# A change to a kernel

A Trainium2 kernel in raw Bass. Each change is traced through the code before it is run; then its result is given, and at the end why.

## The inputs

From the reference program:

~~~python
D_MODEL = 2048
BATCH = 1
SEQ = 256
DEPTH = 1
DEC_BATCH = 8
DEC_SEQ = 1
PAST_LEN = 2048
PAGE_SIZE = 128
MIX_WIDTH = D_MODEL
RW_WIDTH = MIX_WIDTH // 2
RW_HEAD = 64
RW_HEADS = RW_WIDTH // RW_HEAD
RW_LORA_W = 64
RW_LORA_A = 64
RW_LORA_G = 160
RW_COLS = 3 * RW_WIDTH + RW_LORA_W + RW_LORA_A + RW_LORA_G
RW_SPLITS = (RW_WIDTH, 2 * RW_WIDTH, 3 * RW_WIDTH, 3 * RW_WIDTH + RW_LORA_W, 3 * RW_WIDTH + RW_LORA_W + RW_LORA_A)
RW_LNX_EPS = 64e-5
NSA_WIDTH = MIX_WIDTH - RW_WIDTH
NSA_DK = 64
NSA_HEADS = NSA_WIDTH // NSA_DK
NSA_KV_HEADS = 4
NSA_GROUP = NSA_HEADS // NSA_KV_HEADS
NSA_KV = NSA_KV_HEADS * NSA_DK
CMP_STRIDE = 16
CMP_BLOCK = 2 * CMP_STRIDE
CMP_HID = 128
SLC_BLOCK = 64
SLC_RATIO = SLC_BLOCK // CMP_STRIDE
N_SEL = 16
WINDOW = 512
NSA_QBLK = 64
NSA_SPLITS = tuple(NSA_WIDTH + i * NSA_KV for i in range(7))
NSA_COLS = NSA_WIDTH + 6 * NSA_KV + 3 * NSA_HEADS
IN_COLS = RW_COLS + NSA_COLS
MEM_TOKENS = 256
X_HEADS = 4
X_HEAD_DIM = 128
~~~

The reference program's inputs, by name, type and shape:

~~~text
x_prompt: float32 [1, 256, 2048]
x_sample: float32 [8, 1, 2048]
mem_prompt: float32 [1, 256, 2048]
state_rwkv_shift: float32 [8, 3360]
state_rwkv_wkv: float32 [8, 16, 64, 64]
cache_cmp_k: float32 [160, 128, 4, 64]
cache_cmp_v: float32 [160, 128, 4, 64]
cache_slc_k: float32 [160, 128, 4, 64]
cache_slc_v: float32 [160, 128, 4, 64]
cache_win_k: float32 [8, 512, 4, 64]
cache_win_v: float32 [8, 512, 4, 64]
cache_mem_k: float32 [8, 256, 4, 128]
cache_mem_v: float32 [8, 256, 4, 128]
page_table: int32 [8, 16]
norm_mix_g: float32 [2048]
w_in: float32 [2048, 5968]
rw_mu: float32 [3360]
rw_w0: float32 [1024]
rw_w2: float32 [64, 1024]
rw_a0: float32 [1024]
rw_a2: float32 [64, 1024]
rw_g2: float32 [160, 1024]
rw_k_k: float32 [1024]
rw_k_a: float32 [1024]
rw_r_k: float32 [16, 64]
rw_lnx_g: float32 [1024]
rw_lnx_b: float32 [1024]
cmp_w1: float32 [2, 32, 64, 128]
cmp_b1: float32 [2, 128]
cmp_w2: float32 [2, 128, 64]
nsa_norm_g: float32 [1024]
w_out: float32 [2048, 2048]
norm_x_g: float32 [2048]
mem_norm_g: float32 [2048]
xq: float32 [2048, 512]
xk: float32 [2048, 512]
xv: float32 [2048, 512]
xo: float32 [512, 2048]
norm_ffn_g: float32 [2048]
peer_wq: float32 [2048, 2048]
peer_sub_keys: float32 [8, 2, 128, 128]
peer_u: float32 [16384, 2048]
peer_v: float32 [16384, 2048]
norm_f_g: float32 [2048]
~~~

## The kernel

This version passes the check below. Parts that the changes do not touch are left out, as marked.

~~~python
from contextlib import ExitStack
import numpy as np
import concourse.bass as bass
from concourse import mybir
ALU = mybir.AluOpType
ACT = mybir.ActivationFunctionType
AX = mybir.AxisListType.X
F32 = mybir.dt.float32
U32 = mybir.dt.uint32
I32 = mybir.dt.int32
BF16 = mybir.dt.bfloat16
ds = bass.DynSlice
P = 128
D = 2048
KC = D // P
TP, TS = 256, 8
T = TP + TS
RWC = 27
C_R, C_K, C_V, C_WA, C_G = 0, 8, 16, 24, 25
C_Q, C_KC, C_VC, C_KS, C_VS, C_KW, C_VW, C_GL = 27, 35, 37, 39, 41, 43, 45, 47
NCH = 48
CH = 32
NB = TP // CH
NCB = TP // 16 - 1
N_PHYS = 160
PG = 16
NCS = 127
NBLK = 33
RING = 4
# ... lines 30 to 50 left out
    def put(name, v, rows=P):
# ... lines 52 to 56 left out
    same = p // CH == f // CH
# ... lines 58 to 81 left out
        def sb(st, name, shape, dt=F32):
            names[0] += 1
            return st.enter_context(nc.sbuf_tensor(f"{name}_{names[0]}", shape, dt))
        def sem(name):
            names[0] += 1
            return top.enter_context(nc.semaphore(f"{name}_{names[0]}"))
        ps = top.enter_context(nc.psum_tensor("ps", [P, 8, 512], F32))
        con = sb(top, "con", [P, NCON])
        vec = sb(top, "vec", [P, NVEC])
        def cst(name, rows=P):
            a, n = CON[name]
            return con[0:rows, a:a + n]
# ... lines 94 to 96 left out
        ident, ones, bones = cst("ident"), cst("ones"), cst("bones")
        dve_step, act_step, pool_step = sem("dve_step"), sem("act_step"), sem("pool_step")
        steps = {"dve": 0, "act": 0, "pool": 0}
        def link(eng, ins):
            steps["dve"] += 1
            ins.then_inc(dve_step, 1)
            eng.wait_ge(dve_step, steps["dve"])
# ... lines 104 to 222 left out
        g.sb = sb
        g.sem = sem
        g.ps = ps
        g.cst = cst
        g.vcol = vcol
        g.ident = ident
        g.ones = ones
        g.bones = bones
        g.link = link
# ... lines 232 to 253 left out
                uT = sb(s3, "uT", [P, NCH, T])
# ... lines 255 to 270 left out
            wv = sb(st, "wv", [P, KC, 512])
# ... lines 272 to 294 left out
    nc, d, ps = g.nc, g.d, g.ps
# ... lines 296 to 324 left out
    nc, ps = g.nc, g.ps
# ... lines 326 to 340 left out
    nc, d, ps, sb, sem, link, alink = g.nc, g.d, g.ps, g.sb, g.sem, g.link, g.alink
    ident, vcol, cst = g.ident, g.vcol, g.cst
# ... lines 343 to 460 left out
def rwkv_prompt(g, uT, kp, b_, sg, tmp, rt, y):
    nc, d, ps, sb, sem, link, alink = g.nc, g.d, g.ps, g.sb, g.sem, g.link, g.alink
    ident, cst = g.ident, g.cst
    r, kk, v = uT[:, 0:8, 0:TP], uT[:, 8:16, 0:TP], uT[:, 16:24, :]
    bt, kt = b_[:, :, 0:TP], kp[:, :, 0:TP]
    with ExitStack() as st:
        pc = sb(st, "pc", [P, NB, 8])
        state = sb(st, "state", [P, NB + 1, 8, 64])
# ... lines 469 to 471 left out
        with nc.Block() as block:
            @block.vector
            def _(dve):
# ... lines 475 to 484 left out
                dve.tensor_tensor(kt, e, kt, ALU.mult).then_inc(s_x, 1)
# ... lines 486 to 489 left out
            def _(act):
                act.wait_ge(s_cum, 1)
                act.activation(e, cum, ACT.Exp, scale=DECAY).then_inc(s_e, 1)
                act.wait_ge(s_x, 1)
                act.activation(e, cum, ACT.Exp, scale=-DECAY).then_inc(s_e, 1)
                act.wait_ge(s_x, 2)
                act.activation(e, t2, ACT.Exp, scale=DECAY).then_inc(s_e, 1)
# ... lines 497 to 499 left out
        with nc.Block() as block:
# ... lines 501 to 512 left out
            def _(dve):
                for m in range(8):
                    dve.wait_ge(s_mm, m + 1)
                    dve.tensor_tensor(y[:, m, 0:TP], ps[:, m % 4, 0:TP], y[:, m, 0:TP], ALU.add).then_inc(s_used, 1)
        g.loads([(d["o_pwkv"], state[:, NB, :, :])])
def rwkv_tile(g, tile, uT, bt, kt, v, pc, state, qT, y, spare):
    nc, ps, sb, sem, link = g.nc, g.ps, g.sb, g.sem, g.link
    ident, cst = g.ident, g.cst
    tok = slice(tile * P, (tile + 1) * P)
    tri = cst("tri")
    with ExitStack() as st:
        rows4 = sb(st, "rows4", [P, 4, 8, P])
        w = sb(st, "w", [P, 16, P])
        at = sb(st, "at", [P, 4, 8, 64])
        s_tr, s_cp = sem("rows_turned"), sem("rows_copied")
        with nc.Block() as block:
            @block.tensor
            def _(pe):
                for m in range(8):
                    if m >= 4:
                        pe.wait_ge(s_cp, m - 3)
                    for n, src in enumerate((uT[:, 8 + m, tok], bt[:, m, tok], kt[:, m, tok], v[:, m, tok])):
                        mm = pe.transpose(ps[:, m % 4, n * P:(n + 1) * P], src, ident)
                    mm.then_inc(s_tr, 1)
            @block.vector
            def _(dve):
                for m in range(8):
                    dve.wait_ge(s_tr, m + 1)
                    dve.tensor_copy(rows4[:, :, m, :], ps[:, m % 4, :].rearrange("p (n c) -> p n c", n=4)
                                    ).then_inc(s_cp, 1)
# ... lines 543 to 555 left out
        with nc.Block() as block:
            @block.tensor
            def _(pe):
                def step(n, grp, B, b0):
                    heads = heads_of(grp)
                    if n == 0:
                        for i, (m, h) in enumerate(heads):
                            rows = slice(64 * h, 64 * h + 64)
                            arm = uT[rows, m:m + 9:8, tok]
                            half = slice(256 * (i % 2), 256 * (i % 2) + 256)
# ... lines 566 to 603 left out
                    else:
                        for i, (m, h) in enumerate(heads):
                            rows = slice(64 * h, 64 * h + 64)
                            for c in range(4):
                                tk = slice(CH * c, CH * c + CH)
# ... lines 609 to 621 left out
            def _(dve):
                def answer(n, grp, B, b0, count):
                    def wide(x):
                        return x.rearrange("p i t -> p (i t)")
                    if n == 0:
                        strict = tri[:, 0:P].unsqueeze(1).broadcast_to([P, 2, P])
                        incl = tri[:, P:2 * P].unsqueeze(1).broadcast_to([P, 2, P])
                        for i2 in range(2):
# ... lines 630 to 635 left out
                            last = dve.tensor_tensor(B["rk"][:, 0, two, :], bankk[:, :, 0, :], incl, ALU.mult)
                    elif n == 1:
# ... lines 638 to 641 left out
                        last = dve.tensor_copy(wide(B["nv"][:, 0, :, :]), ps[:, b0 + 1, 0:256])
                    elif n < 10:
                        q = (n - 2) // 2
                        a, b = q % 2, (q + 1) % 2
                        if n % 2 == 0:
                            if q < 3:
                                dve.tensor_copy(wide(B["xs"][:, b, :, :]), ps[:, b0 + 1, :])
                            last = dve.tensor_copy(wide(B["ms"][:, b, :, :]), ps[:, b0, :])
                        else:
                            dve.wait_ge(s_v, count - 1)
                            last = dve.tensor_tensor(wide(B["rs"][:, b, :, :]), ps[:, b0 + 2, :],
                                                     wide(B["rs"][:, a, :, :]), ALU.add)
                    elif n == 10:
                        last = dve.tensor_copy(wide(w[:, 4 * grp:4 * grp + 4, :]), ps[:, b0 + 3, :])
                    elif n == 11:
                        m2 = slice(2 * grp, 2 * grp + 2)
                        dve.tensor_tensor(qT[:, m2, tok], ps[:, b0, 0:256].rearrange("p (m t) -> p m t", m=2),
                                          uT[:, m2, tok], ALU.add)
                        last = dve.tensor_copy(y[:, m2, tok], ps[:, b0 + 1, 0:256].rearrange("p (m t) -> p m t", m=2))
                    else:
                        m2 = slice(2 * grp, 2 * grp + 2)
                        for h in range(2):
                            rows = slice(64 * h, 64 * h + 64)
                            eye = ident[rows, rows].unsqueeze(1).broadcast_to([64, 2, 64])
                            for c in range(4):
                                last = dve.tensor_tensor(at[rows, c, m2, :], ps[rows, b0 + c, 0:P].rearrange(
                                    "p (m j) -> p m j", m=2), eye, ALU.add)
                    last.then_inc(s_v, 1)
                count = 0
                for two in range(2):
                    for n in range(STEPS):
                        for k in range(2):
                            dve.wait_ge(s_pe, count + 1)
                            answer(n, 2 * two + k, bufs[k], 4 * k, count)
                            count += 1
        s_st, s_ev = sem("state_mm"), sem("state_new")
# ... lines 678 to 705 stand in the diff
    ident = g.ident
    with ExitStack() as st:
        S = sb(st, "S", [P, 64, 64])
        big = sb(st, "big", [P, 64, 64])
        vs = sb(st, "vs", [P, 6, 64])
        packed = sb(st, "packed", [P, 6, TS, 8])
        sa = sb(st, "sa", [P, 64])
        yr = sb(st, "yr", [P, 64])
        s_in, s_pk, s_tr, s_cp, s_y, s_yt, s_out = (sem(n) for n in (
            "st_in", "packed", "turned", "rows", "y_rows", "y_turned", "st_out"))
        with nc.Block() as block:
            @block.sync
            def _(sp):
                sp.dma_start(S[:, :, :].rearrange("p i j -> p (i j)"), d["wkv"]).then_inc(s_in, 16)
                sp.wait_ge(s_y, 1)
                sp.dma_start(d["o_swkv"], S[:, :, :].rearrange("p i j -> p (i j)")).then_inc(s_out, 16)
                sp.wait_ge(s_out, 16)
            @block.tensor
            def _(pe):
# ... lines 725 to 731 left out
                mm.then_inc(s_tr, 1)
# ... lines 733 to 738 left out
            def _(dve):
# ... lines 740 to 743 left out
                dve.wait_ge(s_tr, 1)
                dve.tensor_copy(vs[:, :, :].rearrange("p n c -> p (n c)"), ps[:, 0, 0:384]).then_inc(s_cp, 1)
                dve.wait_ge(s_cp, 2)
# ... lines 747 to 759 left out
                dve.tensor_reduce(yr[:, :], big[:, :, :], AX, ALU.add).then_inc(s_y, 1)
# ... lines 761 to 764 left out
            def _(act):
                act.wait_ge(s_cp, 1)
                act.activation(vs[:, 5, :], vs[:, 5, :], ACT.Exp, scale=DECAY).then_inc(s_cp, 1)
def nsa_prompt(g, uT, cat):
    nc, d, ps, sb, sem, link = g.nc, g.d, g.ps, g.sb, g.sem, g.link
    ident, cst, vcol = g.ident, g.cst, g.vcol
    with ExitStack() as st:
        vnat = sb(st, "vnat", [P, 2, 2, 256])
        gates = sb(st, "gates", [P, 2, 48])
        kcb = sb(st, "kcb", [P, 2, NCB])
        vcb = sb(st, "vcb", [NCB, 4, 64])
        with ExitStack() as s1:
# ... lines 777 to 779 left out
            s_in, s_sg, s_mm, s_cp, s_h = (sem(n) for n in ("np_in", "np_gates", "np_mm", "np_copied", "np_hid"))
            with nc.Block() as block:
# ... lines 782 to 819 left out
                def _(act):
                    act.activation(uT[0:48, C_GL, :], uT[0:48, C_GL, :], ACT.Sigmoid).then_inc(s_sg, 1)
                    for kv in range(2):
                        act.wait_ge(s_mm, 4 + kv)
                        for h in range(2):
                            act.activation(hid[:, kv, h, :, :],
                                           ps[:, 3 + 2 * kv + h, 0:2 * NCB].rearrange("p (a c) -> p a c", a=2),
                                           ACT.Gelu_apprx_tanh, bias=vcol("b1", kv)).then_inc(s_h, 1)
                @block.vector
                def _(dve):
                    for n in range(2):
                        dve.wait_ge(s_mm, n + 1)
                        dve.tensor_copy(vnat[:, n, :, :].rearrange("p t c -> p (t c)"), ps[:, n, :])
                    dve.wait_ge(s_mm, 3)
                    dve.tensor_copy(gates[:, :, :].rearrange("p t c -> p (t c)"), ps[:, 2, 0:96])
                    dve.wait_ge(s_mm, 6)
# ... lines 836 to 843 stand in the diff
        s_pad, s_sc, s_m, s_nm, s_ex, s_p, s_tr, s_pt, s_pv, s_o = (sem(n) for n in (
            "padded", "scores", "masked", "maxima", "exps", "weights", "turned", "turned_copied", "products", "taken"))
        with nc.Block() as block:
            @block.tensor
            def _(pe):
# ... lines 849 to 867 stand in the diff
                    pair = u // 2
                    if h == 0 and pair >= 2:
                        pe.wait_ge(s_o, pair - 1)
                    kc = (2 * p + h) * 64
# ... lines 872 to 884 stand in the diff
                pv(N - 1)
            @block.vector
# ... lines 887 to 911 stand in the diff
                    dst = gates_p[:, t, :].rearrange("p (h n) -> p h n", n=3)
                    dve.tensor_copy(dst[:, :, 0:2], src[:, :, 1:3])
                    dve.tensor_scalar(dst[:, :, 2], src[:, :, 0], cst("cvalid")[:, t:t + 1], None, ALU.mult)
                link(dve, dve.memset(S[:, :, 2, :], NEG))
                for u in range(N + 1):
                    if u < N:
                        first(u)
                    if u >= 1:
                        second(u - 1)
# ... lines 921 to 937 stand in the diff
                    act.activation(cat[:, 8 + 4 * p + gq, t * P:(t + 1) * P], ps[:, 6 + pair % 2, 0:P],
                                   ACT.Copy).then_inc(s_o, 1)
                for u in range(N + 2):
                    if u < N:
                        exps(u)
                    if 1 <= u <= N:
                        copy(u - 1)
                    if u >= 3 and u % 2 == 1:
                        take((u - 3) // 2)
def nsa_sample(g, uT, cat):
    nc, d, ps, sb, sem, link, alink = g.nc, g.d, g.ps, g.sb, g.sem, g.link, g.alink
    ident, ones, cst, vcol = g.ident, g.ones, g.cst, g.vcol
    PW = 2 * P
    with ExitStack() as st:
        free = uT[:, 0:RWC, :].rearrange("p c t -> p (c t)")
        Q = free[:, 0:16 * P]
        vcb = sb(st, "vcb", [P, 8, 256])
# ... lines 955 to 986 left out
        with ExitStack() as s1:
# ... lines 988 to 993 left out
            kcb = sb(s1, "kcb", [P, 2, NCS])
# ... lines 995 to 998 left out
            with nc.Block() as block:
                @block.sync
                def _(sp):
                    sp.dma_start(w1[:, :, :, :], d["cmp_w1"]).then_inc(s_in, 16)
                    sp.dma_start(w2[:, :, :], d["cmp_w2"]).then_inc(s_in, 16)
                    for b in range(TS):
                        if b >= 2:
                            sp.wait_ge(s_done, b - 1)
                        with sp.Fori(0, PG) as j:
                            page = sp.value_load(ptab[0:1, ds(j + b * PG, 1)], min_val=0, max_val=N_PHYS - 1)
# ... lines 1009 to 1012 left out
                def _(pe):
                    pe.wait_ge(s_in, 32)
                    for b in range(TS):
                        pe.wait_ge(s_pg[b % 2], 16 * PG * (b // 2 + 1))
# ... lines 1017 to 1054 left out
                def _(act):
                    for m in range(2 * TS):
                        act.wait_ge(s_lh, 2 * m + 1)
                        act.activation(lo[:, :], ps[:, 5, :], ACT.Copy).then_inc(s_lo, 1)
                        act.wait_ge(s_hs, m + 1)
                        act.activation(hid[:, :, :], hs[:, :, :], ACT.Gelu_apprx_tanh, bias=vcol("b1", m % 2)
                                       ).then_inc(s_hid, 1)
                @block.vector
                def _(dve):
                    for m in range(2 * TS):
                        dve.wait_ge(s_lh, 2 * m + 2)
                        dve.wait_ge(s_lo, m + 1)
                        dve.tensor_tensor(hs[:, :, :], ps[:, 6, :].rearrange("p (k c) -> p k c", k=4)[:, :, 1:P],
                                          lo[:, :].rearrange("p (k c) -> p k c", k=4)[:, :, 0:NCS], ALU.add
                                          ).then_inc(s_hs, 1)
                        dve.wait_ge(s_cb, m + 1)
                        if m % 2 == 0:
                            if m >= 2:
                                dve.wait_ge(s_c, m // 2)
                            dve.tensor_copy(kcb[:, :, :], ps[:, 7, 0:256].rearrange("p (a c) -> p a c", a=2)[:, :, 0:NCS]
                                            ).then_inc(s_cbc, 1)
                        else:
# ... lines 1077 to 1088 stand in the diff
            with nc.Block() as block:
# ... lines 1090 to 1101 stand in the diff
                    dve.tensor_copy(wk[:, :, :, 0], uT[:, C_KW:C_KW + 2, TP:T].rearrange("p a b -> p b a")
                                    ).then_inc(s_new, 1)
                @block.tensor
                def _(pe):
                    pe.wait_ge(s_new, 1)
                    for b in range(TS):
                        for p in range(2):
                            pe.matmul(ps[:, 5, :], q_of(p, b), wk[:, b, p, :],
                                      start=(b == 0 and p == 0), stop=(b == TS - 1 and p == 1))
                            pe.matmul(ps[:, 6, 0:1], q_of(p, b), uT[:, C_KS + p, TP + b:TP + b + 1],
                                      start=(b == 0 and p == 0), stop=(b == TS - 1 and p == 1))
        A_W, A_C, A_N, A_E = 2048, 2560, 2560 + NCS, 2560 + P
        W = sb(st, "W", [P, A_E])
        pT = sb(st, "pT", [P, 21, P])
        nm, sm, gr = (sb(st, n, [P, 3]) for n in ("nm", "sm", "gr"))
        with ExitStack() as s1:
            imp = sb(s1, "imp", [32, 4 * NBLK + 4])
            ims = sb(s1, "ims", [32, NBLK])
            wk2 = sb(s1, "wk2", [32, NBLK])
# ... lines 1121 to 1123 left out
            with nc.Block() as block:
                @block.vector
                def _(dve):
                    link(dve, dve.tensor_copy(W[:, A_C:A_C + NCS], ps[:, 4, 0:NCS]))
                    link(dve, dve.tensor_reduce(nm[:, 0:1], W[:, A_C:A_C + NCS], AX, ALU.max))
                    dve.tensor_scalar(nm[:, 0:1], nm[:, 0:1], -0.125, None, ALU.mult).then_inc(s_v, 1)
# ... lines 1130 to 1159 left out
                    dve.tensor_scalar(nm[:, 1:3], nm[:, 1:3], -0.125, None, ALU.mult).then_inc(s_v, 1)
# ... lines 1161 to 1169 left out
                def _(act):
                    act.wait_ge(s_v, 1)
                    act.activation(W[:, A_C:A_N], W[:, A_C:A_N], ACT.Exp, scale=0.125, bias=nm[:, 0:1],
                                   accum_out=sm[:, 0:1]).then_inc(s_a, 1)
                    act.wait_ge(s_v, 4)
                    act.activation(W[:, 0:A_W], W[:, 0:A_W], ACT.Exp, scale=0.125, bias=nm[:, 1:2],
                                   accum_out=sm[:, 1:2])
                    act.activation(W[:, A_N:A_E], W[:, A_N:A_E], ACT.Exp, scale=0.125, bias=nm[:, 1:2])
                    act.activation(W[:, A_W:A_C], W[:, A_W:A_C], ACT.Exp, scale=0.125, bias=nm[:, 2:3],
                                   accum_out=sm[:, 2:3]).then_inc(s_a, 1)
                @block.tensor
                def _(pe):
                    pe.wait_ge(s_v, 2)
                    pe.matmul(ps[0:32, 7, 0:NCS], cst("gsum"), W[:, A_C:A_N], start=True, stop=True).then_inc(s_p, 1)
                    pe.wait_ge(s_v, 3)
                    pe.matmul(ps[:, 7, P:P + NBLK], cst("gexp", 32), wk2[:, :], start=True, stop=True).then_inc(s_p, 1)
        with ExitStack() as s1:
            wv = sb(s1, "wv", [P, TS, 4, PW])
            diag = sb(s1, "diag", [P, 2, P])
# ... lines 1189 to 1194 stand in the diff
                @block.sync
# ... lines 1196 to 1209 stand in the diff
                    for n in range(2):
                        pe.matmul(ps[:, 6, n * P:(n + 1) * P], ones, diag[:, n, :], start=True, stop=True)
                    for n in range(21):
                        if n % 4 == 0 and n >= 8:
                            pe.wait_ge(s_cp, n // 4 - 1)
                        w = P if n < 20 else NCS
                        mm = pe.transpose(ps[0:w, (n // 4) % 2, (n % 4) * P:(n % 4 + 1) * P], W[:, n * P:n * P + w], ident)
                        if n % 4 == 3 or n == 20:
# ... lines 1218 to 1236 stand in the diff
                    link(dve, dve.tensor_scalar(diag[:, 1, :], ident, W[:, A_W:A_W + 1], None, ALU.mult))
                    dve.memset(W[:, A_W:A_W + 1], 0.0).then_inc(s_d, 1)
                    for n in range(6):
# ... lines 1240 to 1256 stand in the diff
                            src = o[rows, 64 * p:64 * p + 64].rearrange("q (b k e) -> q k e b", b=8, k=2)[:, h]
                            dve.tensor_copy(cat[rows, 8 + 4 * p:12 + 4 * p, TP:T], src)
def cross(g, memk, memv, xT, ring):
    nc, d, ps, sb, sem, link = g.nc, g.d, g.ps, g.sb, g.sem, g.link
    ident, cst = g.ident, g.cst
    SC = float(P) ** -0.5
    with ExitStack() as st:
        qx = sb(st, "qx", [P, 4, T])
        ox = sb(st, "ox", [P, 4, T])
        wo = sb(st, "wo", [P, 4, D])
        ck = sb(st, "ck", [P, TS, 4, TP])
        cv = sb(st, "cv", [P, TS, 2, 512])
# ... lines 1269 to 1279 left out
        S = sb(st, "S", [P, 9, TP])
        pT = sb(st, "pT", [P, 9, 2, P])
        mx, nm, sm, rs = (sb(st, n, [P, 9]) for n in ("mx", "nm", "sm", "rs"))
        s_q, s_sc, s_nm, s_ex, s_p, s_tr, s_cp, s_pv, s_o = (sem(n) for n in (
            "x_q", "x_scores", "x_max", "x_exp", "x_weights", "x_turned", "x_copied", "x_products", "x_taken"))
        with nc.Block() as block:
            @block.tensor
            def _(pe):
                for u in range(8):
                    h, t = u // 2, u % 2
                    pe.matmul(ps[:, u // 2, t * TP:(t + 1) * TP], qx[:, h, t * P:(t + 1) * P], memk[:, h, :],
                              start=True, stop=True).then_inc(s_sc, 1)
# ... lines 1292 to 1296 left out
                mm.then_inc(s_sc, 1)
                for u in range(9):
                    r = P if u < 8 else 32
                    pe.wait_ge(s_p, u + 1)
                    if u >= 2:
                        pe.wait_ge(s_cp, u - 1)
                    for m in range(2):
                        mm = pe.transpose(ps[:, 5 + u % 2, m * P:m * P + r], S[0:r, u, m * P:(m + 1) * P], ident[0:r, 0:r])
                    mm.then_inc(s_tr, 1)
                for u in range(8):
                    h = u // 2
                    pe.wait_ge(s_cp, u + 1)
                    if u >= 4:
                        pe.wait_ge(s_o, u - 3)
# ... lines 1311 to 1313 left out
                    mm.then_inc(s_pv, 1)
                pe.wait_ge(s_cp, 9)
# ... lines 1316 to 1320 left out
                mm.then_inc(s_pv, 1)
            @block.vector
            def _(dve):
# ... lines 1324 to 1326 left out
                for u in range(9):
                    r = P if u < 8 else 32
                    src = ps[0:r, u // 2, (u % 2) * TP:(u % 2 + 1) * TP]
                    dve.wait_ge(s_sc, min(2 * (u // 2) + 2, 9))
                    link(dve, dve.tensor_reduce(mx[0:r, u:u + 1], src, AX, ALU.max))
                    dve.tensor_scalar(nm[0:r, u:u + 1], mx[0:r, u:u + 1], -SC, None, ALU.mult).then_inc(s_nm, 1)
                for u in range(9):
# ... lines 1334 to 1336 left out
                    dve.tensor_scalar(S[0:r, u, :], S[0:r, u, :], rs[0:r, u:u + 1], None, ALU.mult).then_inc(s_p, 1)
                for u in range(9):
                    r = P if u < 8 else 32
                    dve.wait_ge(s_tr, u + 1)
                    dve.tensor_copy(pT[:, u, :, 0:r], ps[:, 5 + u % 2, 0:TP].rearrange("p (m t) -> p m t", m=2)[:, :, 0:r]
                                    ).then_inc(s_cp, 1)
                for u in range(8):
                    dve.wait_ge(s_pv, u + 1)
                    dve.tensor_copy(ox[:, u // 2, (u % 2) * P:(u % 2 + 1) * P], ps[:, u % 4, 0:P]).then_inc(s_o, 1)
                dve.wait_ge(s_pv, 9)
# ... lines 1347 to 1349 left out
            def _(act):
                for u in range(9):
                    r = P if u < 8 else 32
                    act.wait_ge(s_nm, min(2 * (u // 2) + 2, 9))
                    act.activation(S[0:r, u, :], ps[0:r, u // 2, (u % 2) * TP:(u % 2 + 1) * TP], ACT.Exp, scale=SC,
                                   bias=nm[0:r, u:u + 1], accum_out=sm[0:r, u:u + 1]).then_inc(s_ex, 1)
        s_mm, s_add = sem("xo_products"), sem("xo_added")
        with nc.Block() as block:
# ... lines 1358 to 1367 left out
            def _(dve):
                for m in range(KC):
                    dve.wait_ge(s_mm, m + 1)
                    dve.tensor_tensor(xT[:, m, :], ps[:, m % 4, 0:T], xT[:, m, :], ALU.add).then_inc(s_add, 1)
def peer(g, xT, ring):
    nc, d, ps, sb, sem, link = g.nc, g.d, g.ps, g.sb, g.sem, g.link
    s_keys, s_res = g.sem("keys_in"), g.sem("residual_out")
    with ExitStack() as st:
        jT, gT = (sb(st, n, [P, T]) for n in ("jT", "gT"))
        rows = sb(st, "rows", [P, T], U32)
        chosen_i = sb(st, "chosen_i", [P, 3, P], BF16)
        H = sb(st, "H", [P, 2, T, P // 2])
# ... lines 1380 to 1394 left out
def activate(g, hf, H, q, keys, spare, s_keys, jT, gT, rows, chosen_i, ring):
    nc, d, ps, sb, sem, link = g.nc, g.d, g.ps, g.sb, g.sem, g.link
    ident, cst = g.ident, g.cst
    landed, used, drained = g.landed, g.used, g.drained
    r0, N = g.rounds[0], P // RING
    g.rounds[0] += N
    LOW = -3e38
    PER = 4
    assert 3 * PER * RING <= P // 2
    with ExitStack() as st:
# ... lines 1405 to 1420 left out
        s_mm, s_cp, s_v, s_e, s_r, s_tr, s_ct = (sem(n) for n in (
            "key_scores", "scores_copied", "shifted", "exps", "choices", "choices_turned", "choices_copied"))
        parts = [(0, P), (P, P), (TP, TS)]
        with nc.Block() as block:
# ... lines 1425 to 1433 left out
            def _(pe):
# ... lines 1435 to 1444 left out
                for t, (a, n) in enumerate(parts):
# ... lines 1446 to 1455 left out
                    mm.then_inc(s_tr, 1)
                rounds(3 * PER, N)
            @block.scalar
            def _(act):
                def rounds(a, b, half=0):
                    with act.Fori(a, b) as i:
                        for k in range(RING):
                            act.wait_ge(used[k], i + (r0 + 1))
                            to = H[:, half, :, ds(i * RING + (k - half * (P // 2)), 1)].rearrange("p t j -> p (t j)")
                            act.activation(to, ps[:, k, 0:T], ACT.Gelu_apprx_tanh).then_inc(drained[k], 1)
                for t, (a, n) in enumerate(parts):
# ... lines 1467 to 1469 left out
                    for c in range(4):
                        ins = act.activation(s[0:n, 4 * c:4 * c + 4, :].rearrange("p a k -> p (a k)"), ps[0:n, 4 + c, :],
                                             ACT.Copy)
                    ins.then_inc(s_cp, 1)
                    rounds(PER * t, PER * t + PER - 1)
                    act.wait_ge(s_v, t + 1)
                    act.activation(res[0:n, 2, :], res[0:n, 2, :], ACT.Exp).then_inc(s_e, 1)
# ... lines 1477 to 1481 left out
            def _(dve):
                def top16(n, x, y, vals, idx, count):
                    for c in range(count):
                        last = dve.max(vals[0:n, c, 0:8], x[0:n, c, :])
                    link(dve, last)
                    for c in range(count):
                        dve.max_index(idx[0:n, c, 0:8], vals[0:n, c, 0:8], x[0:n, c, :])
                        last = dve.match_replace(y[0:n, c, :], vals[0:n, c, 0:8], x[0:n, c, :], LOW)
                    link(dve, last)
                    for c in range(count):
                        last = dve.max(vals[0:n, c, 8:16], y[0:n, c, :])
# ... lines 1493 to 1496 left out
                for t, (a, n) in enumerate(parts):
                    dve.wait_ge(s_cp, t + 1)
# ... lines 1499 to 1506 left out
                    dve.tensor_tensor(res[0:n, 2, :].rearrange("p (h k) -> p h k", k=16), cv[0:n, :, :],
                                      cv[0:n, :, 0:1].broadcast_to([n, 8, 16]), ALU.subtract).then_inc(s_v, 1)
# ... lines 1509 to 1524 left out
                    dve.tensor_tensor(ex, ex, z[0:n, :].unsqueeze(2).broadcast_to([n, 8, 16]), ALU.mult).then_inc(s_r, 1)
# ... lines 1526 to 1538 left out
def combine(g, jT, gT, rows, chosen_i, H, xT, ring):
    nc, d, ps, sb, sem, link = g.nc, g.d, g.ps, g.sb, g.sem, g.link
    cst = g.cst
# ... lines 1542 to 1546 left out
    F = [low[:, KC * T:KC * T + D], high[:, 0:D], high[:, D:2 * D]]
# ... lines 1548 to 1555 left out
    N = len(groups)
# ... lines 1557 to 1706 left out
    wide = np.zeros((D, NCH * P), w.dtype)
# ... lines 1708 to 1770 left out
~~~

## The check

Each version is built for the chip and then run in the instruction-level simulator with its race detector on. The run must end, and the outputs must be finite and agree with the reference within bounds. A version can fail by a data race, a semaphore race, a deadlock, NaN or inf, wrong values, a read of memory that it has not written, or a refusal by the build. The simulator fills memory that was never written with NaN and refuses most reads of bytes that still belong to an earlier tile.

## Change 1, to the kernel above

~~~diff
--- before.py
+++ after.py
@@ -678,28 +678,35 @@
         with nc.Block() as block:
             @block.tensor
             def _(pe):
+                for m in range(8):
+                    for h in range(2):
+                        rows = slice(64 * h, 64 * h + 64)
+                        for c in range(4):
+                            tk = slice(CH * c, CH * c + CH)
+                            pe.matmul(ps[rows, c, m * 64:m * 64 + 64], rows4[tk, 1, m, 64 * h:64 * h + 64],
+                                      w[tk, 4 * (m // 2) + 2 * h + m % 2, 64:P], start=(m == 0), stop=False,
+                                      tile_position=(CH * c, 64 * h), skip_group_check=True)
+                        for c in range(4):
+                            tk = slice(CH * c, CH * c + CH)
+                            pe.matmul(ps[rows, c, m * 64:m * 64 + 64], rows4[tk, 2, m, 64 * h:64 * h + 64],
+                                      rows4[tk, 3, m, 64 * h:64 * h + 64], start=False, stop=False,
+                                      tile_position=(CH * c, 64 * h), skip_group_check=True)
                 for c in range(4):
-                    tk = slice(CH * c, CH * c + CH)
                     if c >= 1:
                         pe.wait_ge(s_ev, c)
                     for m in range(8):
                         for h in range(2):
                             rows = slice(64 * h, 64 * h + 64)
-                            out = ps[rows, c % 2, m * 64:m * 64 + 64]
-                            pos = (CH * c, 64 * h)
-                            pe.matmul(out, rows4[tk, 1, m, 64 * h:64 * h + 64], w[tk, 4 * (m // 2) + 2 * h + m % 2, 64:P],
-                                      start=True, stop=False, tile_position=pos)
-                            pe.matmul(out, rows4[tk, 2, m, 64 * h:64 * h + 64], rows4[tk, 3, m, 64 * h:64 * h + 64],
-                                      start=False, stop=False, tile_position=pos)
-                            mm = pe.matmul(out, at[rows, c, m, :], state[rows, 4 * tile + c, m, :],
-                                           start=False, stop=True)
+                            mm = pe.matmul(ps[rows, c, m * 64:m * 64 + 64], at[rows, c, m, :],
+                                           state[rows, 4 * tile + c, m, :], start=False, stop=(m == 7),
+                                           skip_group_check=True)
                     mm.then_inc(s_st, 1)
             @block.vector
             def _(dve):
                 for c in range(4):
                     dve.wait_ge(s_st, c + 1)
                     n = 4 * tile + c
-                    dve.tensor_tensor(state[:, n + 1, :, :], ps[:, c % 2, :].rearrange("p (m j) -> p m j", m=8),
+                    dve.tensor_tensor(state[:, n + 1, :, :], ps[:, c, :].rearrange("p (m j) -> p m j", m=8),
                                       pc[:, n, :].unsqueeze(2).broadcast_to([P, 8, 64]), ALU.mult).then_inc(s_ev, 1)
 def rwkv_sample(g, r, v, kk, kp, b_, sg, y):
     nc, d, ps, sb, sem, link = g.nc, g.d, g.ps, g.sb, g.sem, g.link
@@ -836,8 +843,8 @@
                     dve.tensor_copy(kcb[:, :, :].rearrange("p a c -> p (a c)"), ps[:, 7, 0:2 * NCB])
                     dve.tensor_copy(vcb[:, :, :].rearrange("p a c -> p (a c)"), ps[0:NCB, 7, 64:320])
         gates_p = sb(st, "gates_p", [P, 2, 48])
-        S = sb(st, "S", [P, 2, 3, TP])
-        mx, nm, sm, gr = (sb(st, n, [P, 2, 3]) for n in ("mx", "nm", "sm", "gr"))
+        S = sb(st, "S", [P, 3, 3, TP])
+        mx, nm, sm, gr = (sb(st, n, [P, 3, 3]) for n in ("mx", "nm", "sm", "gr"))
         pT = sb(st, "pT", [P, 2, 5, P])
         units = [(p, gq, t, h) for p in range(2) for gq in range(4) for t in range(2) for h in range(2)]
         N = len(units)
@@ -849,19 +856,23 @@
                 def scores(u):
                     p, gq, t, h = units[u]
                     rows = slice(64 * h, 64 * h + 64)
+                    w = (t + 1) * P
                     q = uT[rows, C_Q + 4 * p + gq, t * P:(t + 1) * P]
                     if u >= 2:
                         pe.wait_ge(s_m, u - 1)
-                    pe.matmul(ps[:, h, 0:TP], q, uT[rows, C_KS + p, 0:TP], start=True, stop=True)
-                    pe.matmul(ps[:, h, TP:2 * TP], q, uT[rows, C_KW + p, 0:TP], start=True, stop=True)
-                    pe.matmul(ps[:, 2 + h, 0:NCB], q, kcb[rows, p, :], start=True, stop=True).then_inc(s_sc, 1)
+                    pe.matmul(ps[:, h, 0:w], q, uT[rows, C_KS + p, 0:w], start=True, stop=True)
+                    pe.matmul(ps[:, h, TP:TP + w], q, uT[rows, C_KW + p, 0:w], start=True, stop=True)
+                    pe.matmul(ps[:, 2, h * 64:h * 64 + NCB], q, kcb[rows, p, :], start=True, stop=True).then_inc(s_sc, 1)
                 def turn(u):
+                    t = units[u][2]
                     pe.wait_ge(s_p, u + 1)
-                    if u >= 1:
-                        pe.wait_ge(s_pt, u)
-                    for n in range(4):
-                        pe.transpose(ps[:, 4, n * P:(n + 1) * P], S[:, u % 2, n // 2, (n % 2) * P:(n % 2 + 1) * P], ident)
-                    pe.transpose(ps[0:NCB, 5, 0:P], S[:, u % 2, 2, 0:NCB], ident).then_inc(s_tr, 1)
+                    if u >= 2:
+                        pe.wait_ge(s_pt, u - 1)
+                    for n in range(2):
+                        for kt in range(t + 1):
+                            k = n * (t + 1) + kt
+                            pe.transpose(ps[:, 3 + u % 2, k * P:(k + 1) * P], S[:, u % 3, n, kt * P:(kt + 1) * P], ident)
+                    pe.transpose(ps[0:NCB, 5, (u % 2) * P:(u % 2 + 1) * P], S[:, u % 3, 2, 0:NCB], ident).then_inc(s_tr, 1)
                 def pv(u):
                     p, gq, t, h = units[u]
                     pe.wait_ge(s_pt, u + 1)
@@ -872,13 +883,14 @@
                     out = ps[64 * h:64 * h + 64, 6 + pair % 2, 0:P]
                     for n in range(2):
                         for kt in range(t + 1):
-                            pe.matmul(out, vnat[:, n, kt, kc:kc + 64], pT[:, u % 2, 2 * n + kt, :],
+                            pe.matmul(out, vnat[:, n, kt, kc:kc + 64], pT[:, u % 2, n * (t + 1) + kt, :],
                                       start=(n == 0 and kt == 0), stop=False)
                     pe.matmul(out, vcb[:, 2 * p + h, :], pT[0:NCB, u % 2, 4, :], start=False, stop=True).then_inc(s_pv, 1)
                 scores(0)
+                scores(1)
                 for u in range(N):
-                    if u + 1 < N:
-                        scores(u + 1)
+                    if u + 2 < N:
+                        scores(u + 2)
                     turn(u)
                     if u >= 1:
                         pv(u - 1)
@@ -887,25 +899,28 @@
             def _(dve):
                 def first(u):
                     p, gq, t, h = units[u]
+                    w = (t + 1) * P
                     dve.wait_ge(s_sc, u + 1)
-                    if u >= 2:
-                        dve.wait_ge(s_tr, u - 1)
-                    mask = cst("causal")[:, t * TP:(t + 1) * TP].unsqueeze(1).broadcast_to([P, 2, TP])
-                    dve.tensor_tensor(S[:, u % 2, 0:2, :], ps[:, h, :].rearrange("p (a k) -> p a k", a=2), mask, ALU.add)
-                    dve.tensor_tensor(S[:, u % 2, 2, 0:NCB], ps[:, 2 + h, 0:NCB],
+                    if u >= 3:
+                        dve.wait_ge(s_tr, u - 2)
+                    mask = cst("causal")[:, t * TP:t * TP + w].unsqueeze(1).broadcast_to([P, 2, w])
+                    dve.tensor_tensor(S[:, u % 3, 0:2, 0:w], ps[:, h, :].rearrange("p (a k) -> p a k", a=2)[:, :, 0:w], mask,
+                                      ALU.add)
+                    dve.tensor_tensor(S[:, u % 3, 2, 0:NCB], ps[:, 2, h * 64:h * 64 + NCB],
                                       cst("cmask")[:, t * NCB:(t + 1) * NCB], ALU.add).then_inc(s_m, 1)
                     dve.wait_ge(s_m, u + 1)
-                    link(dve, dve.tensor_reduce(mx[:, u % 2, :], S[:, u % 2, :, :], AX, ALU.max))
-                    dve.tensor_scalar(nm[:, u % 2, :], mx[:, u % 2, :], -0.125, None, ALU.mult).then_inc(s_nm, 1)
+                    link(dve, dve.tensor_reduce(mx[:, u % 3, :], S[:, u % 3, :, 0:w], AX, ALU.max))
+                    dve.tensor_scalar(nm[:, u % 3, :], mx[:, u % 3, :], -0.125, None, ALU.mult).then_inc(s_nm, 1)
                 def second(u):
                     p, gq, t, h = units[u]
+                    w = (t + 1) * P
                     a = ((2 * p + h) * 4 + gq) * 3
                     dve.wait_ge(s_ex, u + 1)
-                    link(dve, dve.reciprocal(gr[:, u % 2, :], sm[:, u % 2, :]))
-                    link(dve, dve.tensor_tensor(gr[:, u % 2, :], gr[:, u % 2, :], gates_p[:, t, a:a + 3], ALU.mult))
-                    dve.tensor_scalar(S[:, u % 2, 2, 0:NCB], S[:, u % 2, 2, 0:NCB], gr[:, u % 2, 2:3], None, ALU.mult)
-                    dve.tensor_tensor(S[:, u % 2, 0:2, :], S[:, u % 2, 0:2, :],
-                                      gr[:, u % 2, 0:2].unsqueeze(2).broadcast_to([P, 2, TP]), ALU.mult
+                    link(dve, dve.reciprocal(gr[:, u % 3, :], sm[:, u % 3, :]))
+                    link(dve, dve.tensor_tensor(gr[:, u % 3, :], gr[:, u % 3, :], gates_p[:, t, a:a + 3], ALU.mult))
+                    dve.tensor_scalar(S[:, u % 3, 2, 0:NCB], S[:, u % 3, 2, 0:NCB], gr[:, u % 3, 2:3], None, ALU.mult)
+                    dve.tensor_tensor(S[:, u % 3, 0:2, 0:w], S[:, u % 3, 0:2, 0:w],
+                                      gr[:, u % 3, 0:2].unsqueeze(2).broadcast_to([P, 2, w]), ALU.mult
                                       ).then_inc(s_p, 1)
                 for t in range(2):
                     src = gates[:, t, :].rearrange("p (h n) -> p h n", n=3)
@@ -921,17 +936,20 @@
             @block.scalar
             def _(act):
                 def exps(u):
+                    w = (units[u][2] + 1) * P
                     act.wait_ge(s_nm, u + 1)
-                    for n, w in enumerate((TP, TP, NCB)):
-                        ins = act.activation(S[:, u % 2, n, 0:w], S[:, u % 2, n, 0:w], ACT.Exp, scale=0.125,
-                                             bias=nm[:, u % 2, n:n + 1], accum_out=sm[:, u % 2, n:n + 1])
+                    for n, k in enumerate((w, w, NCB)):
+                        ins = act.activation(S[:, u % 3, n, 0:k], S[:, u % 3, n, 0:k], ACT.Exp, scale=0.125,
+                                             bias=nm[:, u % 3, n:n + 1], accum_out=sm[:, u % 3, n:n + 1])
                     ins.then_inc(s_ex, 1)
                 def copy(u):
+                    k = 2 * (units[u][2] + 1)
                     act.wait_ge(s_tr, u + 1)
                     if u >= 2:
                         act.wait_ge(s_pv, u - 1)
-                    act.activation(pT[:, u % 2, 0:4, :].rearrange("p n t -> p (n t)"), ps[:, 4, :], ACT.Copy)
-                    act.activation(pT[0:NCB, u % 2, 4, :], ps[0:NCB, 5, 0:P], ACT.Copy).then_inc(s_pt, 1)
+                    act.activation(pT[:, u % 2, 0:k, :].rearrange("p n t -> p (n t)"), ps[:, 3 + u % 2, 0:k * P], ACT.Copy)
+                    act.activation(pT[0:NCB, u % 2, 4, :], ps[0:NCB, 5, (u % 2) * P:(u % 2 + 1) * P], ACT.Copy
+                                   ).then_inc(s_pt, 1)
                 def take(pair):
                     p, gq, t, _ = units[2 * pair]
                     act.wait_ge(s_pv, 2 * pair + 2)
@@ -1077,12 +1095,12 @@
                             dve.tensor_copy(vcb[0:NCS, m // 2, :], ps[0:NCS, 7, 256:512]).then_inc(s_cbc, 1)
         VS = 4
         vpages = sb(st, "vpages", [P, VS, PG, PW])
-        s_vp = [sem(f"vpages{k}") for k in range(VS)]
-        def value_pages(eng, b):
-            with eng.Fori(0, PG) as j:
+        s_vp = [[sem(f"vpages{k}_{m}") for m in range(4)] for k in range(VS)]
+        def value_pages(eng, b, m):
+            with eng.Fori(4 * m, 4 * m + 4) as j:
                 page = eng.value_load(ptab[0:1, ds(j + b * PG, 1)], min_val=0, max_val=N_PHYS - 1)
                 eng.dma_start(vpages[:, b % VS, ds(j, 1), :],
-                              d["slc_v"][ds(page, 1), :, :].rearrange("a p n -> p a n")).then_inc(s_vp[b % VS], 16)
+                              d["slc_v"][ds(page, 1), :, :].rearrange("a p n -> p a n")).then_inc(s_vp[b % VS][m], 16)
         with ExitStack() as s1:
             wk = sb(s1, "wk", [P, TS, 2, 512])
             s_in, s_new, s_w = sem("window_in"), sem("window_new"), sem("window_scores")
@@ -1090,12 +1108,14 @@
                 @block.sync
                 def _(sp):
                     sp.dma_start(wk[:, :, :, :], d["win_k"]).then_inc(s_in, 16)
-                    value_pages(sp, 0)
-                    value_pages(sp, 2)
+                    for m in range(4):
+                        value_pages(sp, 0, m)
+                        value_pages(sp, 2, m)
                 @block.scalar
                 def _(act):
-                    value_pages(act, 1)
-                    value_pages(act, 3)
+                    for m in range(4):
+                        value_pages(act, 1, m)
+                        value_pages(act, 3, m)
                 @block.vector
                 def _(dve):
                     dve.wait_ge(s_in, 16)
@@ -1189,6 +1209,7 @@
             o = sb(s1, "o", [P, P])
             t = sb(s1, "t", [P, P])
             t2 = sb(s1, "t2", [P, P])
+            wide = sb(s1, "wide", [P, 512])
             s_in, s_d, s_tr, s_cp, s_pv, s_o, s_z = (sem(n) for n in (
                 "wv_in", "diag_made", "w_turned", "w_copied", "pv_done", "o_copied", "zeroed"))
             with nc.Block() as block:
@@ -1196,14 +1217,16 @@
                 def _(sp):
                     sp.dma_start(wv[:, :, :, :], d["win_v"]).then_inc(s_in, 16)
                     sp.wait_ge(g.stored, g.n_stored[0])
-                    for b in range(VS, TS, 2):
-                        sp.wait_ge(s_pv, b - VS + 1)
-                        value_pages(sp, b)
+                    for m in range(4):
+                        sp.wait_ge(s_pv, m + 1)
+                        value_pages(sp, VS, m)
+                        value_pages(sp, VS + 2, m)
                 @block.scalar
                 def _(act):
-                    for b in range(VS + 1, TS, 2):
-                        act.wait_ge(s_pv, b - VS + 1)
-                        value_pages(act, b)
+                    for m in range(4):
+                        act.wait_ge(s_pv, m + 1)
+                        value_pages(act, VS + 1, m)
+                        value_pages(act, VS + 3, m)
                 @block.tensor
                 def _(pe):
                     pe.wait_ge(s_d, 1)
@@ -1218,19 +1241,30 @@
                             mm.then_inc(s_tr, 1)
                     pe.wait_ge(s_cp, 6)
                     pe.wait_ge(s_in, 16)
-                    for b in range(TS):
-                        pe.wait_ge(s_vp[b % VS], 16 * PG * (b // VS + 1))
-                        for p in range(2):
-                            cols = slice(p * 64 + b * 8, p * 64 + b * 8 + 8)
-                            pc = slice(p * P, (p + 1) * P)
-                            for n in range(16):
-                                pe.matmul(ps[:, 7, cols], vpages[:, b % VS, n, pc], pT[:, n, cols],
-                                          start=(n == 0), stop=False)
-                            for n in range(4):
-                                pe.matmul(ps[:, 7, cols], wv[:, b, n, pc], pT[:, 16 + n, cols], start=False, stop=False)
-                            mm = pe.matmul(ps[:, 7, cols], vcb[0:NCS, b, pc], pT[0:NCS, 20, cols],
-                                           start=False, stop=True)
-                        mm.then_inc(s_pv, 1)
+                    def cols(half, bb):
+                        a = 32 * (2 * half + bb // 2)
+                        return slice(a, a + 32)
+                    for half in range(2):
+                        def product(bb, w, x, start=False, stop=False):
+                            return pe.matmul(ps[32 * bb:32 * bb + 32, 7, half * PW:(half + 1) * PW], w, x, start=start,
+                                             stop=stop, tile_position=(0, 32 * bb))
+                        for n in range(16):
+                            for bb in range(4):
+                                if n % 4 == 0:
+                                    pe.wait_ge(s_vp[bb][n // 4], 64 * (half + 1))
+                                mm = product(bb, pT[:, n, cols(half, bb)], vpages[:, bb, n, :], start=(n == 0))
+                            if n % 4 == 3:
+                                mm.then_inc(s_pv, 1)
+                        for n in range(4):
+                            for bb in range(4):
+                                product(bb, pT[:, 16 + n, cols(half, bb)], wv[:, 4 * half + bb, n, :])
+                        for bb in range(4):
+                            mm = product(bb, pT[0:NCS, 20, cols(half, bb)], vcb[0:NCS, 4 * half + bb, :], stop=True)
+                    mm.then_inc(s_pv, 1)
+                    pe.wait_ge(s_o, 1)
+                    for n in range(4):
+                        mm = pe.transpose(ps[:, 5, n * P:(n + 1) * P], wide[:, n * P:(n + 1) * P], ident)
+                    mm.then_inc(s_z, 1)
                 @block.vector
                 def _(dve):
                     dve.tensor_scalar(diag[:, 0, :], ident, W[:, A_N:A_E], None, ALU.mult)
@@ -1240,17 +1274,27 @@
                         dve.wait_ge(s_tr, n + 1)
                         k = 4 if n < 5 else 1
                         w = P if n < 5 else NCS
-                        dve.tensor_copy(pT[0:w, 4 * n:4 * n + k, :].rearrange("p n t -> p (n t)"), ps[0:w, n % 2, 0:k * P]
-                                        ).then_inc(s_cp, 1)
+                        to = pT[0:w, 4 * n:4 * n + k, :].rearrange("q n (c p r) -> q n p c r", p=2, r=16)
+                        of = ps[0:w, n % 2, 0:k * P].rearrange("q (n p c r) -> q n p c r", p=2, c=4, r=16)
+                        dve.tensor_copy(to, of).then_inc(s_cp, 1)
                     for n, (c0, dst) in enumerate(((C_VS, t), (C_VW, t2))):
                         new = uT[:, c0:c0 + 2, TP:T]
                         dve.tensor_tensor(dst[:, :].rearrange("p (a b r) -> p a b r", a=2, b=8),
                                           ps[:, 6, n * P:(n + 1) * P].rearrange("p (a b r) -> p a b r", a=2, b=8),
                                           new.unsqueeze(3).broadcast_to([P, 2, 8, 8]), ALU.mult)
                     link(dve, dve.memset(o[:, 0:1], 0.0))
-                    dve.wait_ge(s_pv, TS)
                     link(dve, dve.tensor_tensor(t[:, :], t[:, :], t2[:, :], ALU.add))
-                    link(dve, dve.tensor_tensor(o[:, :], ps[:, 7, 0:P], t[:, :], ALU.add))
+                    dve.wait_ge(s_pv, 9)
+                    dve.tensor_copy(wide[:, :], ps[:, 7, :]).then_inc(s_o, 1)
+                    dve.wait_ge(s_z, 1)
+                    back = ps[:, 5, :].rearrange("q (h p f r) -> q h p f r", h=2, p=2, f=2)
+                    sums = [x[:, :].rearrange("q (p h f c e) -> q p h f c e", p=2, h=2, f=2, c=2) for x in (o, t)]
+                    for p in range(2):
+                        for c in range(2):
+                            a = 40 * c + 16 * p
+                            last = dve.tensor_tensor(sums[0][:, p, :, :, c, :], back[:, :, p, :, a:a + 8],
+                                                     sums[1][:, p, :, :, c, :], ALU.add)
+                    link(dve, last)
                     for p in range(2):
                         for h in range(2):
                             rows = slice(64 * h, 64 * h + 64)
~~~

### Trace

1. The hunks in order.
 - rwkv_tile: the chunk products move ahead of the state loop. Banks 0..3 (one per c) replace `c % 2`, start becomes `(m == 0)`, and `skip_group_check` is added.
 - nsa_prompt: `S`, `mx`, `nm`, `sm`, `gr` go from 2 to 3 slots.
 - PE part: scores run two units ahead. Widths become w = (t+1)*P. Compressed scores move from bank `2 + h` to bank 2 at column h*64. Turned tiles go to bank `3 + u % 2`, and the compressed turn to bank 5 at (u%2)*P.
 - DVE and ACT parts follow, with a changed wait on DVE.
 - nsa_sample loads: `s_vp` becomes 4x4 semaphores, and `value_pages` takes a quarter m.
 - nsa_sample products: new `wide` [P,512], reordered `pT` columns, products in bank 7 by quadrant and half, transposes back through bank 5, and `s_pv` up to 9.

2. rwkv accumulation. Does one start per bank and half suffice? For h=0, c=0, m=0, `start=(m == 0)` clears the bits of bank 0 in quadrants 0 and 1 and writes columns 0:64. The second product at m=0 adds. At m=1 columns 64:128 have clear bits, so the first product overwrites and the second adds. At m=7 the columns are 448:512. The h=1 group has quadrants 2 and 3, with its own start. This is the "first_mm only on the first matmul, disjoint columns" idiom that the Trainium skill's PSUM page gives. The `at` matmul later adds on set bits.

3. rwkv order. Row tile 32c always writes bank c, so neighbouring row tiles never share a bank. DVE reads bank c after `dve.wait_ge(s_st, c + 1)`. PE writes bank c+1 only after `pe.wait_ge(s_ev, c)` with c now one higher, so the read of bank c has ended. All products into banks 0..3 precede the first `s_st`. `state` index 4*tile+c is written before `s_ev` reaches c. Closed.

4. nsa_prompt slots. `first(u)` rewrites `S[:, u % 3]` after `s_tr >= u-2`, that is turn(u-3), the last reader of the slot. `nm[u%3]` was read by exps(u-3), which second(u-3) awaited through `s_ex`. `S[:, :, 2, :]` is set to NEG across all three slots, so the reduce over 0:w reads written bytes at n=2. At t=0 only 0:128 is used throughout: masks, reduce, exps, scaling, turn (k=0,1), copy k=2, and pv index n*1+kt. At t=1, k=4 and the index is n*2+kt. Indices agree.

5. nsa_prompt waits. PE issues scores(0) and scores(1) with no wait, then scores(2) after `s_m >= 1`, then turn(0) after `s_p >= 1`. DVE runs first(0), first(1), second(0), so turn(0) is reachable. In the middle, scores(u+2) needs first(u), turn(u) needs copy(u-2), and copy(u) needs pv(u-2); each comes earlier in its own engine's order. At the last trips take(15) waits for `s_pv` 32, which pv(31) supplies. No cycle.

6. Banks 0 and 1 in scores. Unit u writes bank u%2 after `s_m >= u-1`, meaning first(u-2) has read it. First(u-1) reads the other bank. Closed.

7. Bank 2 in scores. The new line is `pe.matmul(ps[:, 2, h * 64:h * 64 + NCB], ...)`, and the DVE line is `dve.tensor_tensor(S[:, u % 3, 2, 0:NCB], ps[:, 2, h * 64:h * 64 + NCB], ...)`. Is the PE write for unit u ordered against the DVE read for unit u-1? Unit 0 uses columns 0:15 and unit 1 columns 64:79, both in bank 2 on all four quadrants.
 - First trip: `scores(0)` raises `s_sc` to 1. DVE may then run first(0), reading bank 0 and then bank 2. PE goes straight on to `scores(1)`, whose `if u >= 2` guard is false, so it writes bank 2 with no wait.
 - Middle trip, u=10: scores(10) waits for `s_m >= 9`, which is first(8). First(9) needs `s_sc >= 10`, already given by scores(9), and `s_tr >= 7`, given by turn(6). Its bank 2 read and the write of scores(10) have no order either way.
 - Last trip: scores(31) waits for `s_m >= 30`, first(29); first(30) is free to read.
 The bytes are disjoint, but the PSUM page says an access by two engines to one bank and quadrant collides even at disjoint columns. The old `2 + h` gave the two units separate banks, and the wait `u - 1` was enough only for that. No other wait orders them. The suspicion stands.

8. Bank 5 in turn. `turn(u)` waits for `s_pt >= u-1`, which is copy(u-2). Copy(u-1) reads `ps[0:NCB, 5, ...]` on ACT while turn(u) transposes into the other half of bank 5, both in quadrant 0. Could `s_p >= u+1` order them? It implies second(u) and exps(u), but ACT issues copy(u-1) after exps(u). Could a pv order them? Before turn(u), PE has issued pv(u-2), which waited for `s_pt >= u-1` and at times for an earlier take through `s_o`. So copy(u-1) and turn(u) are unordered. This is a second conflict of the same kind. Banks 3 and 4 alternate and are covered by copy(u-2).

9. nsa_sample pages. A quarter is 4 DMAs of 16, so 64 per semaphore, and the waits are 64 and 128. The refill of quarter m waits for `s_pv >= m+1`, raised after n = 4m+3 over all four bb, so the old pages are read. `s_pv` totals 4 + 4 + 1 = 9, matching `dve.wait_ge(s_pv, 9)`. Full counts are used on each semaphore, and the second 64 is issued only after the first was consumed. Closed.

10. Products. Quadrant bb of bank 7 takes columns half*256..+256. The start of half 1 clears bits but not the finished data of half 0. Column tiles 0, 32, 64, 96 in one bank are allowed, with one row tile. `pT` column c*32+p*16+r with c=b//2 matches `cols`: b=7 gives half 1, bb 3, a=96.

11. Way back. Row 32bb+16p+8(b%2)+e with bb=2f+c gives f*64 + 40c + 16p + e, equal to `a`. Output column p*64 + 32h + 16f + 8c + e is p*64 + 8b + e. `wide` is fully written before `s_o`, and bank 5 is read after `s_z`. The `pT` copy has four free dimensions, which the four-dimension operand layout holds. Space for `wide` (+2 KiB) and `S` (+3 KiB) cannot be totalled, since allocations are left out; the same holds for the semaphore count.

12. Weighing. The sample and rwkv parts trace clean. The unguarded sharing of bank 2 by PE and DVE comes first in program order, already between scores(1) and first(0), and bank 5 repeats it with ACT. No value goes wrong in the bytes themselves, so a detector blind to banks would let it through. Nothing orders the accesses, however, so a data race by bank conflict is the forecast.

Verdict before the run: it fails with a data race (chance of passing: 23 in 100).

### Result

The version failed with a data race.

~~~text
PsumBankConflict: PSUM bank conflict (core 0): PE WRITE(ps) and the earlier PE WRITE(ps) both use PSUM bank 2, partitions 0-31, and nothing orders them: the earlier instruction is PE instruction #2355 and engine PE is only synchronized with PE instructions through #2352. PSUM collision: two Tensor Engine matmuls from different row tiles (stationary operands at SBUF partitions 0 and 64, tiling mode 64x128) write the same PSUM bank quadrant (partitions 0-127 and 0-127) without ordering. The PE array runs different row tiles of one tiling mode concurrently; on trn2 this is NRT error 1004 (PSUM_COLLISION) at 4 or more fp32 columns per matmul and silently wrong sums at 1-2 columns.
Prior Instruction I-3444 :  PE Matmult out=[dt.float32@ps_set+1024:[[4096, 128], [1, 15]]] in=[dt.float32@kcb_105_set:[[30, 64], [1, 15]], dt.float32@uT_27_set+7128:[[12672, 64], [1, 128]]] start_tensor_calc=True stop_tensor_calc=True tile_size=(64, 128) tile_position=(0, 0)  update:S[scores_123]++1
Current Instruction I-3447 :  PE Matmult out=[dt.float32@ps_set+1088:[[4096, 128], [1, 15]]] in=[dt.float32@kcb_105_set+1920:[[30, 64], [1, 15]], dt.float32@uT_27_set+818136:[[12672, 64], [1, 128]]] start_tensor_calc=True stop_tensor_calc=True tile_size=(64, 128) tile_position=(64, 0)  update:S[scores_123]++1
~~~

## Trying a fix

The message is about PE against PE. The prior matmul writes bank 2 from offset 1024 with its stationary operand at partition 0, the current one from offset 1088 with partition 64. These are scores(0) and scores(1), whose `rows` follow h. The change moved both from `2 + h` to `ps[:, 2, h * 64:h * 64 + NCB]`, so two row tiles share all quadrants, and disjoint columns do not help. Step 7 saw this sharing only against DVE. The wait `s_m >= u - 1` covers unit u-2 alone. The third matmul must wait for first(u-1), `s_m >= u`, which orders both the PE write and the DVE read. At t=1 no bank has free columns in 0, 1, 3 or 4, so a wait serves better than a move. Step 8's sharing, turn(u) in bank 5 against ACT's copy(u-1), likewise needs `s_pt >= u` before its last transpose.

~~~diff
--- before.py
+++ after.py
@@ -863,4 +863,6 @@
                     pe.matmul(ps[:, h, 0:w], q, uT[rows, C_KS + p, 0:w], start=True, stop=True)
                     pe.matmul(ps[:, h, TP:TP + w], q, uT[rows, C_KW + p, 0:w], start=True, stop=True)
+                    if u >= 1:
+                        pe.wait_ge(s_m, u)
                     pe.matmul(ps[:, 2, h * 64:h * 64 + NCB], q, kcb[rows, p, :], start=True, stop=True).then_inc(s_sc, 1)
                 def turn(u):
@@ -873,4 +875,6 @@
                             k = n * (t + 1) + kt
                             pe.transpose(ps[:, 3 + u % 2, k * P:(k + 1) * P], S[:, u % 3, n, kt * P:(kt + 1) * P], ident)
+                    if u >= 1:
+                        pe.wait_ge(s_pt, u)
                     pe.transpose(ps[0:NCB, 5, (u % 2) * P:(u % 2 + 1) * P], S[:, u % 3, 2, 0:NCB], ident).then_inc(s_tr, 1)
                 def pv(u):
~~~

Each bank 2 write now follows first(u-1), and each bank 5 write follows copy(u-1). The wide scores still run two units ahead. The new risk is a deadlock: scores(u+2) needs first(u+1), which needs second(u-1) and turn(u-2), both reachable from PE work already issued. Turn(u) needs copy(u-1), which needs only pv(u-3). No space or semaphore is added. A hidden fault in the later nsa_sample part remains the main doubt. Chance of passing: 85 in 100.

The patched version passed the check.

The run passes with both waits; it was not run on a chip. The patch cures the PE pair and, by the waits, the DVE read. The bank 5 wait was never tested alone; its need rests on the waits that step 8 read. "which needs only pv(u-3)" is false: copy(u-1) also waits for turn(u-1) by `act.wait_ge(s_tr, u + 1)` and follows exps(u). Given up are the overlaps of the compressed product with first(u-1) and of the last transpose with copy(u-1).

## Why change 1 failed

The rule is in the message and in the PSUM page of the Trainium skill: different row tiles of one tiling mode must not write one bank (by quadrant, as measured) without synchronization. Before the change, `ps[:, 2 + h, 0:NCB]` gave each row tile its own bank.

A chip would be harmed too: at 15 columns per matmul the message and the page give error 1004 (not run).

The trace in hindsight. Right outcome, partly by another pair: step 7 decided it by finding bank 2 shared without a wait, but named PE against DVE where the message names PE against PE. That PE/DVE race is real by the waits, not run alone, and gone in the patched version.
Step 3, "neighbouring row tiles never share a bank": this holds for the chunk products only; the `at` matmuls of rows 0 and 64 both write bank c, in different quadrants.
Step 12, "No value goes wrong in the bytes": the PSUM page says colliding reads mostly return wrong data.
Step 8's bank 5 conflict is real by the waits, not run alone; the patched version waits for `s_pt` at u before the last transpose. Step 11 left space and the semaphore count open on omitted lines; the patched version's pass settles both.

To carry over. When a change packs outputs of matmuls whose operands start at different partitions into one PSUM bank, check the PE writes against each other for row tile, bank and quadrant, as well as PE against the readers; disjoint columns do not separate them.
